# A change to a kernel

A Trainium2 kernel in raw Bass. Each change is traced through the code before it is run; then its result is given, and at the end why.

## The inputs

From the reference program:

~~~python
D_MODEL = 1024
BATCH = 1
SEQ = 1024
DEPTH = 1
DEC_BATCH = 8
DEC_SEQ = 4
PAST_LEN = 4096
PAGE_SIZE = 128
MLA_HEADS = 16
QK_NOPE = 64
QK_ROPE = 32
V_HEAD = 64
Q_LORA = 384
KV_LORA = 256
ROPE_THETA = 10000.0
Q_BLOCK = 128
ATTN_SCALE = (QK_NOPE + QK_ROPE) ** -0.5
SSM_EXPAND = 2
D_INNER = SSM_EXPAND * D_MODEL
SSM_HEADDIM = 64
SSM_HEADS = D_INNER // SSM_HEADDIM
SSM_GROUPS = 4
SSM_STATE = 128
CONV_WIDTH = 4
CONV_DIM = D_INNER + 2 * SSM_GROUPS * SSM_STATE
SSD_CHUNK = 256
D_FF = ((8 * D_MODEL // 3 + 255) // 256) * 256
ALPHA = (2.0 * DEPTH) ** 0.25
BETA = (8.0 * DEPTH) ** -0.25
IN_SPLITS = (Q_LORA, KV_LORA, QK_ROPE, D_INNER, CONV_DIM, SSM_HEADS, 2 * D_MODEL)
IN_OFFSETS = tuple(sum(IN_SPLITS[:i + 1]) for i in range(len(IN_SPLITS) - 1))
D_IN_PROJ = sum(IN_SPLITS)
kernel_name = "hybrid_mla_ssd_gated_deepnorm_step"
~~~

The reference program's inputs, by name, type and shape:

~~~text
x_prompt: float32 [1, 1024, 1024]
x_sample: float32 [8, 4, 1024]
cache_ckv: float32 [1, 320, 128, 256]
cache_kpe: float32 [1, 320, 128, 32]
state_ssm: float32 [1, 8, 32, 64, 128]
state_conv: float32 [1, 8, 3, 3072]
page_table: int32 [8, 32]
w_in: float32 [1, 1024, 7872]
b_gate: float32 [1, 2048]
q_norm_g: float32 [1, 384]
kv_norm_g: float32 [1, 256]
w_uq: float32 [1, 384, 1536]
w_ukv: float32 [1, 256, 2048]
conv_w: float32 [1, 4, 3072]
conv_b: float32 [1, 3072]
dt_bias: float32 [1, 32]
a_log: float32 [1, 32]
d_skip: float32 [1, 32]
ssm_norm_g: float32 [1, 2048]
w_branch_a: float32 [1, 1024, 1024]
w_branch_b: float32 [1, 2048, 1024]
w_out: float32 [1, 1024, 1024]
ln1_g: float32 [1, 1024]
ln1_b: float32 [1, 1024]
w_ffn_gate: float32 [1, 1024, 2816]
w_ffn_up: float32 [1, 1024, 2816]
w_ffn_down: float32 [1, 2816, 1024]
ln2_g: float32 [1, 1024]
ln2_b: float32 [1, 1024]
~~~

## The kernel

This version passes the check below. Parts that the changes do not touch are left out, as marked.

~~~python
from contextlib import ExitStack, contextmanager
import math
import numpy as np
import concourse.bass as bass
from concourse import mybir
F32 = mybir.dt.float32
F32R = mybir.dt.float32r
BF16 = mybir.dt.bfloat16
I32 = mybir.dt.int32
ALU = mybir.AluOpType
ACT = mybir.ActivationFunctionType
AX = mybir.AxisListType.X
# ... lines 13 to 17 left out
HEADS, NOPE, ROPE, VH = 16, 64, 32, 64
# ... lines 19 to 37 left out
        self.sem, self.n, self.loops = sem, 0, []
# ... lines 39 to 43 left out
    def adds(self, by):
        self.n += by
        return by
    def next(self, by=1):
        self.n += by
        return self.value()
# ... lines 50 to 56 left out
def pairs(k, d):
    return {k[f"{n}{b}"]: v for n, v in d.items() for b in range(2)}
@contextmanager
def looped(eng, count, per):
    begun = {t: t.n for t in per}
    with eng.Fori(0, count) as i:
        for t, p in per.items():
            t.loops.append((i, p, t.n))
        yield i
    wrong = {t.sem.name: t.n - begun[t] for t, p in per.items() if t.n - begun[t] != p}
    assert not wrong, wrong
    for t, p in per.items():
        t.loops.pop()
        t.n += p * (count - 1)
# ... lines 71 to 75 left out
def constants():
# ... lines 77 to 99 left out
    for i in s:
        for t in range(i % NT, NT):
            c["newkeys"][t:HEADS * NT:NT, i // NT, i] = 0.0
# ... lines 103 to 114 left out
def build(nc, a, o, stop=99, debug=None):
    sems = {}
    taken = {"yt_full0": ("x_full0", 48), "yt_full1": ("x_full1", 32), "gt_full0": ("st_full", 48),
# ... lines 118 to 129 left out
             "inv_ready": ("e_ready", 32), "n_ready": ("dm_ready", 36),
# ... lines 131 to 133 left out
             "qk_hi": ("qn_hi", 3), "qk_lo": ("relu_ready", 36), "inv_done": ("cb_read", 36), "squares_added": ("bf_ready", 2), "tile_read": ("bt_read", 36), "uk_turned": ("norm_rooted", 2), "uk_ready": ("norm_inverted", 2), "lat_ready": ("norm_row", 6),
             "qlat_ready": ("norm_read", 6), "tok_ready": ("prod_ready", 32)}
    def sem(name):
        if name in taken:
            return sem(taken[name][0])
        if name not in sems:
            sems[name] = nc.alloc_semaphore(name)
        return sems[name]
    credit = {f"{name}{b}": by for name, by in (("keys_stored", 32), ("q_stored", 16), ("k_stored", 16),
# ... lines 143 to 145 left out
                                                ("s_read", 1), ("o_read", 1), ("pt_read", 1))
# ... lines 147 to 152 left out
    def scratch(name, shape):
        if debug is not None and name in debug:
# ... lines 155 to 197 left out
    d_q = scratch("d_q", [HEADS, QH, TOK])
    d_k = scratch("d_k", [HEADS, NOPE, SEQ])
    d_v = scratch("d_v", [HEADS, P, SEQ // P * VH])
# ... lines 201 to 204 left out
    d_att = scratch("d_att", [HEADS * VH, TOK])
# ... lines 206 to 307 left out
    QG = NB * HEADS
    HT = HEADS * NT
# ... lines 310 to 312 left out
    wkv = ar("wkv", [P, 2, HEADS * P])
# ... lines 314 to 335 left out
    olat = ar("olat", [P, 2, HEADS, NS])
    oats = ar("oats", [P, HEADS // 2, NS])
    qb, kb, vb = [], [], []
    ar = Arena(low)
    for pp in range(2):
        qk = ar if pp else Arena(base)
        qb.append([qk(f"qb{pp}{h}", [QH, SEQ]) for h in range(2)])
        kb.append([qk(f"kb{pp}{h}", [QH, SEQ]) for h in range(2)])
        if pp == 1:
            at_split = ar.at
            assert ar.at + 4 * SEQ * 4 <= at_wkv
            ar = Arena(at_kvt)
        vb.append([ar(f"vb{pp}{h}", [P, SEQ // P, VH]) for h in range(2)])
    ident_b, after_b = ar("ident_b", [P, P], BF16), ar("after_b", [P, P], BF16)
    assert ar.at <= floor
    at_ukt = ar.at
    ukt = ar("ukt", [NOPE, HEADS, KL])
    qs = ar("qs", [NOPE, HEADS, NS])
    qps = ar("qps", [ROPE, HEADS, NS])
    assert ar.at <= at_kvt + 2 * NPG * P * 4
    ar = Arena(at_g)
    pr = [[ar(f"pr{G}{i}", [P, (4 * G + 4 - i // 2) * P]) for i in range(8)] for G in range(2)]
    ptb = [[ar(f"ptb{slot}{h}", [P, 512]) for h in range(2)] for slot in range(2)]
    att = ar("att", [P, SEQ])
    rowmax, negmax, rowsum, rowinv = (ar(n, [P, 16]) for n in ("rowmax", "negmax", "rowsum", "rowinv"))
    NQ = SEQ // P
    qkh, qkl = [], []
    for pp, homes in enumerate(((at_whi, at_ukt), (at_split, ar.at))):
        ars = [Arena(at) for at in homes]
        qkh.append([[ars[h](f"{t}h{pp}{h}", [QH, SEQ], F32R) for t in "qk"] for h in range(2)])
        qkl.append([[ars[h](f"{t}l{pp}{h}", [QH, SEQ], F32R) for t in "qk"] for h in range(2)])
    ar = Arena(low)
    yt = [ar(f"yt{b}", [P, TOK]) for b in range(2)]
    gt = [ar(f"gt{b}", [P, TOK]) for b in range(2)]
    yz = ar("yz", [P, 4, TOK])
    assert ar.at <= at_wkv
    ahi, alo = ar("ahi", [P, KT, TOK], F32R), ar("alo", [P, KT, TOK], F32R)
    mm = ar("mm", [P, KT, TOK])
    assert ar.at >= at_g
    assert ar.at + 3 * TOK * 4 <= at_prt
    srow, sq2, murow, rsrow = ar("srow", [P, TOK]), ar("sq2", [P, 2, TOK]), ar("murow", [P, TOK]), ar("rsrow", [P, TOK])
    stat, inv = ar("stat", [P, TOK // TS]), ar("inv", [P, TOK // TS])
    at_part = ar.at
    part, gnorm = ar("part", [P, TOK]), [rsrow, ar("gnorm1", [P, TOK])]
    ar = Arena(low)
    fhi, flo = ar("fhi", [P, 4, TOK], F32R), ar("flo", [P, 4, TOK], F32R)
    ar = Arena(at_part)
    gain, offset = ar("gain", [P, D_MODEL]), ar("offset", [P, D_MODEL])
    moments, halves = ar("moments", [P, 9, 2]), ar("halves", [P, 9, 2, 6])
    deviation, factor = ar("deviation", [P, 9]), ar("factor", [P, 9])
    sq4 = [sq2[:, 0], sq2[:, 1], srow[:, :], murow[:, :]]
    fg = [sq2[:, 0], sq2[:, 1]]
    ff = [srow, rsrow]
    ytok = [Arena(low + 34048 + b * 4096)(f"ytok{b}", [P, D_MODEL]) for b in range(9)]
    sqb = yz[:, :, :].rearrange("p a n -> p (a n)")[:, 0:KT * CH].rearrange("p (e n) -> p e n", n=CH)
# ... lines 391 to 397 stand in the diff
    def step_of(g, c):
        return 9 * g + c, (9 * g + c) % 2, (8 * g + c) % SETS if c < 8 else SETS, P if c < 8 else NS
    block = nc.Block()
    o_ckv = [o["ckv_prompt"][0, 0], o["ckv_sample"][0].rearrange("b t c -> (b t) c")]
    o_kpe = [o["kpe_prompt"][0, 0], o["kpe_sample"][0].rearrange("b t c -> (b t) c")]
    ctx = ExitStack()
    ctx.enter_context(block)
    @block.sync
    def _(sp):
        k = Counts()
        for name, by in credit.items():
            sp.sem_inc(sem(name), by)
        first = where["ones"][0] + where["ones"][1]
        sp.dma_start(cst[:, 0:first], a["table"][:, 0:first]).then_inc(sem("ident_full"), 16)
        unit = [0]
        def weights(pieces):
            s = unit[0] % RAW
            if unit[0] >= RAW:
                sp.wait_ge(sem("unit_split"), k["unit_split"].next())
            for view, src in pieces:
                sp.dma_start(view(raw[:, s]), src).then_inc(sem(f"raw_full{s}"), k[f"raw_full{s}"].adds(16))
            unit[0] += 1
        def columns(n):
            return lambda r: r.rearrange("p (k n) -> p k n", n=n)
        def tile_of(w, col, n=P):
            return w[:, bass.ds(col, n)].rearrange("(k p) n -> p k n", p=P)
        def x_tile(t):
            src = a["x_prompt"][0, t * P:(t + 1) * P, :] if t < 8 else a["x_sample"].rearrange("b t d -> (b t) d")
            sp.dma_start(xst[t % 4][0:src.shape[0], :], src).then_inc(sem(f"x_full{t % 4}"), k[f"x_full{t % 4}"].adds(16))
        weights([(columns(P), tile_of(w_in, C_KV))])
        for t in range(3):
            x_tile(t)
        weights([(columns(P), tile_of(w_in, C_KV + P))])
        x_tile(3)
        for name, at, n in (("b_gate", V_GATE, 16), ("q_norm_g", V_QN, 3), ("kv_norm_g", V_KVN, 2),
                            ("ssm_norm_g", V_SSM, 16), ("ln1_g", V_L1G, 8), ("ln1_b", V_L1B, 8),
                            ("ln2_g", V_L2G, 8), ("ln2_b", V_L2B, 8)):
            sp.dma_start(rows[at:at + n, :], a[name][0].rearrange("(n p) -> n p", p=P)).then_inc(sem("rows_full"), 16)
        sp.dma_start(drow[:, :], a["d_skip"][0].rearrange("(n p) -> n p", p=2)).then_inc(sem("rows_full"), 16)
        for t in range(4, 9):
            sp.wait_ge(sem("x_turned"), k["x_turned"].next())
            x_tile(t)
        def small_unit():
            def part(j):
                return lambda r: r.rearrange("p (k n) -> p k n", n=P)[:, :, 32 * j:32 * j + 32]
            weights([(part(0), tile_of(w_in, C_DT, 32)), (part(1), tile_of(w_in, C_DT, 32)),
                     (part(2), tile_of(w_in, C_PE, 32))] +
                    [(lambda r, h=h: part(3)(r)[:, :, 16 * h:16 * h + 16], tile_of(w_in, C_PE + 16 * (1 - h), 16)) for h in range(2)])
# ... lines 446 to 449 left out
        for j, (r0, r1) in enumerate(((0, R1), (R0, R2))):
            sp.dma_start(rope_t[r0:r1, j, :], a["rope"][j, r0:r1, :]).then_inc(sem("rope_full"), k["rope_full"].adds(16))
        with looped(sp, 2, {k["unit_split"]: 4} | {k[f"raw_full{s}"]: 16 for s in range(RAW)}) as i:
# ... lines 453 to 543 left out
        def rotary_keys(pp, name):
            for h in range(2):
                sp.dma_start(kb[pp][h][NOPE:QH, :], d_kr[:, 0:SEQ]).then_inc(sem(name), k[name].adds(16))
        def queries_keys(pp, pair, name):
            for h in range(2):
                for dst, src in ((qb[pp][h][:, :], one(d_q, pair * 2 + h)[:, 0:SEQ]), (kb[pp][h][0:NOPE, :], one(d_k, pair * 2 + h))):
                    sp.dma_start(dst, src).then_inc(sem(name), k[name].adds(16))
        def head_values(pp, pair):
            for h in range(2):
                sp.dma_start(vb[pp][h][:, :, :].rearrange("p a n -> p (a n)"), one(d_v, pair * 2 + h)).then_inc(sem(f"head_full{pp}"), k[f"head_full{pp}"].adds(16))
# ... lines 554 to 574 left out
        with looped(sp, HEADS // 4 - 1, {k["s_ready"]: 32, k["o_ready"]: 4} | pairs(k, {"head_full": 32, "qk_full": 64})) as i:
# ... lines 576 to 611 left out
        def features(d, row, units, att_g=None):
            for e in range(0, KT, 2):
                if att_g is not None and e in (0, 4):
# ... lines 615 to 629 left out
        with looped(sp, (NF - 1) // 2, {k["unit_split"]: 12} | {k[f"raw_full{s}"]: 48 for s in range(RAW)}) as i:
# ... lines 631 to 645 left out
    def _(pool):
# ... lines 647 to 651 left out
        def split(u, s, pieces=1):
# ... lines 653 to 657 left out
            pool.tensor_tensor(wlo[s][:, :], raw[:, u], whi[s][:, :].bitcast(F32), ALU.subtract).then_inc(sem("unit_split"), k["unit_split"].adds(1))
        for u in range(5):
            split(u % RAW, u % SPLIT)
        split(5 % RAW, 5 % SPLIT, 5)
        def split_units(first, end):
            turns, rest = divmod(end - first, RAW)
            if turns:
                with looped(pool, turns, {k["unit_split"]: 4, k["unit_hi"]: 4, k["unit_done"]: 4} |
                            {k[f"raw_full{s}"]: 16 for s in range(RAW)}):
                    for u in range(first, first + RAW):
                        split(u % RAW, u % SPLIT)
            for u in range(end - rest, end):
                split(u % RAW, u % SPLIT)
        def split_queries(u, s):
# ... lines 672 to 683 left out
            for first, n, dst, at in parts:
                last = pool.tensor_tensor(part(wlo, first, n)[:, :, :, dst], src[:, :, :, at], part(whi, first, n)[:, :, :, dst].bitcast(F32), ALU.subtract)
            last.then_inc(sem("unit_split"), k["unit_split"].adds(1))
        def split_keys_and_values(u, s):
# ... lines 688 to 695 left out
            for j in range(2):
                last = pool.tensor_tensor(lo[:, j], src[:, j], hi[:, j].bitcast(F32), ALU.subtract)
            last.then_inc(sem("unit_split"), k["unit_split"].adds(1))
        for u in range(6, 14):
            split_queries(u, u % SPLIT)
        for u in range(14, 18):
            split_keys_and_values(u, u % SPLIT)
        split_units(18, UNITS[2] + NCONV + 2)
        if stop < 4:
            return
        def ssm_scale(g, c):
            _, b, l, n = step_of(g, c)
            pool.wait_ge(sem("xd_ready"), k["xd_ready"].next())
            pool.tensor_tensor(s_xe[b][0:n], s_xd[b][0:n], dte[0:n, c, g * HG:(g + 1) * HG].unsqueeze(2).broadcast_to([n, HG, SP_]),
                               ALU.mult).then_inc(sem("xe_ready"), k["xe_ready"].adds(1))
        thirds_done = [0]
        def third():
            t = thirds_done[0]
            thirds_done[0] += 1
            if t % 3 == 0 and 3 <= t < THIRDS - 3:
                u = UNITS[2] + NCONV + t // 3 + 1
                split(u % RAW, u % SPLIT)
        pool.wait_ge(sem("prep_read"), 3)
        for i in range(LEAD):
            if i == 3:
                ssm_scale(0, 0)
            third()
        for g in range(SG):
            for c in range(8):
                ssm_scale(g, c + 1)
                third()
                third()
            for q in range(8):
                if third_with(g, q):
                    third()
                if q == 5 and g < SG - 1:
                    ssm_scale(g + 1, 0)
        if stop < 5:
            return
        def cached(b, h, q):
            for dst, src in ((kvb[b], a["cache_ckv"][0]), (kpb[b], a["cache_kpe"][0])):
                pool.indirect_dma_start(
                    out=dst[:, h * NBK:(h + 1) * NBK, :].rearrange("p r c -> p (r c)"), out_offset=None,
                    in_=src.rearrange("n (j r) c -> (n j) (r c)", j=8),
                    in_offset=bass.IndirectOffsetOnAxis(ap=pgx[:, h, q:q + 1], axis=0)).then_inc(
                        sem(f"kv_full{b}{h}"), k[f"kv_full{b}{h}"].adds(16))
        def scale_probs(G, i):
            n = G * 8 + i
            length = (4 * G + 4 - i // 2) * P
# ... lines 745 to 754 stand in the diff
        for h in range(2):
            cached(0, h, 0)
        pool.wait_ge(sem("prompt_over"), 1)
        for q in range(1, NB):
            for h in range(2):
                if q >= 2:
                    pool.wait_ge(sem("kv_used"), k["kv_used"].next())
                cached(q % 2, h, q)
        if stop >= 7:
            split_units(74, TOTAL_UNITS)
    @block.tensor
    def _(pe):
        k = Counts()
        pe.wait_ge(sem("ident_full"), 16)
        split_tiles = [0]
        def tiles_split(n):
            if n > split_tiles[0]:
                pe.wait_ge(sem("x_split"), k["x_split"].next(n - split_tiles[0]))
                split_tiles[0] = n
        def turn_x(t):
            n = P if t < 8 else NS
            pe.wait_ge(sem(f"x_full{t % 4}"), k[f"x_full{t % 4}"].next(16))
            tiles_split(7 if t == 7 else t - 1)
            for j in range(KT):
                last = pe.transpose(x_banks(t)[:, j], xst[t % 4][0:n, j * P:(j + 1) * P], ident[0:n, 0:n])
            last.then_inc(sem("x_turned"), k["x_turned"].adds(1))
        def first_third(u, c):
            if c == 0:
                pe.wait_ge(sem("unit_split"), k["unit_split"].next())
            tiles_split((3, 6, 9)[c])
            for i in range(3 * KT):
                j, part = divmod(i, 3)
                w, x = ((whi, xhi), (whi, xlo), (wlo, xhi))[part]
                last = pe.matmul(ps[:, 3 * u + c, 0:CH], w[u][:, j * P:(j + 1) * P], x[:, j, c * CH:(c + 1) * CH], start=i == 0, stop=i == 3 * KT - 1)
            if c == 2:
                last.then_inc(sem("unit_done"), k["unit_done"].adds(1))
        for t in range(3):
            turn_x(t)
        first_third(0, 0)
        turn_x(3)
        turn_x(4)
        first_third(1, 0)
        turn_x(5)
        turn_x(6)
        first_third(0, 1)
        turn_x(7)
        turn_x(8)
        first_third(1, 1)
# ... lines 803 to 809 left out
        def products(b, hi, lo, xh, xl, kt, chunks, m=P, ready=None, between={}):
            n = 3 * kt
            for i in range(n):
# ... lines 813 to 818 left out
                for c, (at, width) in enumerate(chunks):
# ... lines 820 to 860 left out
        def query_pair(p):
            pe.wait_ge(sem("unit_split"), k["unit_split"].next())
            for part, at in enumerate((P, 0)):
# ... lines 864 to 881 left out
        def keys_and_values(s):
            pe.wait_ge(sem("unit_split"), k["unit_split"].next())
            hi, lo = whi[s % 2], wlo[s % 2]
            for half in range(2):
# ... lines 886 to 889 left out
                for t in range(4 * half, 4 * half + 4):
                    if t % 2 == 0 and s:
                        pe.wait_ge(sem("v_read"), k["v_read"].next())
                    for i in range(6):
                        j, part = divmod(i, 3)
# ... lines 895 to 959 left out
        def third():
            t = thirds_done[0]
            u, c = divmod(t, 3)
# ... lines 963 to 970 left out
            for i in range(3 * KT):
                j, part = divmod(i, 3)
# ... lines 973 to 1015 left out
        def ssm_samples(g):
# ... lines 1017 to 1030 left out
            for q in range(NB):
# ... lines 1032 to 1047 left out
                for j, (r, bank, at) in enumerate(UPD):
# ... lines 1049 to 1086 left out
        def scores(pp, G, i, whole=False):
            q, h, b = 4 * G + 3 - i // 2, i % 2, i % 2
            if G == 0 and i == 0 and not whole:
                pe.wait_ge(sem(f"head_full{pp}"), k[f"head_full{pp}"].next(32))
                pe.wait_ge(sem("qk_lo"), k["qk_lo"].next(4))
            first_bank = 2 * b + (i // 2 % 2 if G == 0 else 0)
            pe.wait_ge(sem(f"s_read{b}"), k[f"s_read{b}"].held() - (1 if G == 0 and i >= 2 else 0))
            length = (q + 1) * P
            for c in range(0, length, 512):
                w = min(512, length - c)
                bank = ps[:, first_bank + c // 512, 0:w]
                if whole:
                    pe.matmul(bank, qb[pp][h][:, q * P:(q + 1) * P], kb[pp][h][:, c:c + w], start=True, stop=True)
                else:
                    (qh_, kh), (ql, kl) = qkh[pp][h], qkl[pp][h]
                    for part, (x, y) in enumerate(((qh_, kh), (qh_, kl), (ql, kh))):
# ... lines 1103 to 1107 left out
        def turn_probs(G, kb_):
            c0 = max(kb_ - 4 * G, 0)
            if kb_ >= 4 * G:
                pe.wait_ge(sem("n_ready"), k["n_ready"].next(2))
# ... lines 1112 to 1126 left out
        def later_rows(pp, final=False):
            for i in range(8):
                scores(pp, 1, i, final)
                if i % 2 == 0:
                    turn_probs(0, 3 - i // 2)
                    if i:
                        weigh(pp, 0, 4 - i // 2)
                    elif not final:
                        weigh(1 - pp, 1, 0)
        def earlier_rows(pp, more=True):
            for i in range(8):
                if more:
                    scores(1 - pp, 0, i)
                turn_probs(1, 7 - i)
                if not more and stop >= 6:
                    turn_key_weights(i)
                if i:
                    weigh(pp, 1, 8 - i)
                else:
                    weigh(pp, 0, 0)
        def turn_key_weights(i):
            if i == 0:
                pe.wait_ge(sem("late_full"), k["late_full"].next(96))
                for b in range(2):
                    pe.wait_ge(sem(f"s_read{b}"), k[f"s_read{b}"].same())
# ... lines 1152 to 1157 left out
        per_two = {k["s_ready"]: 32, k["n_ready"]: 32, k["o_ready"]: 4} | {k["qk_lo"]: 8} | pairs(k, {"head_full": 32, "s_read": 16, "pt_read": 24,
# ... lines 1159 to 1166 left out
        later_rows(0, True)
        with looped(pe, HEADS // 4 - 1, per_two):
            earlier_rows(0)
            later_rows(1)
            earlier_rows(1)
            later_rows(0)
        earlier_rows(0)
        later_rows(1)
        earlier_rows(1, False)
# ... lines 1176 to 1181 left out
        for j in range(2):
            for h in range(HEADS):
# ... lines 1184 to 1188 left out
        def turn_keys(b, i, first=False):
# ... lines 1190 to 1195 left out
            for r in range(4):
                if i < 2:
                    src = kpb[b][:, 16 * i + 4 * r:16 * i + 4 * r + 4, :].rearrange("p r c -> p (r c)")
                else:
                    g, j = divmod(i - 2, 2)
# ... lines 1201 to 1247 left out
        def sequence(b, more):
            key_scores(b)
            turns = iter(range(18))
            def turn_some(n):
                for _ in range(n if more else 0):
# ... lines 1253 to 1256 left out
            for r, n in enumerate((2, 3, 3, 3)):
# ... lines 1258 to 1261 left out
        with looped(pe, NB // 2 - 1, {k[n]: v for n, v in (("cur_ready", 10), ("keys_turned4", 36), ("scores_ready", 8), ("new_ready", 2),
# ... lines 1263 to 1275 left out
        for h in range(HEADS):
# ... lines 1277 to 1336 left out
        def unit_third(u, c, ready=None):
# ... lines 1338 to 1341 left out
            for i in range(3 * KT):
                j, part = divmod(i, 3)
# ... lines 1344 to 1399 left out
        with looped(pe, (NF - 1) // 2, {k["unit_split"]: 12, k["unit_done"]: 12, k["res_half"]: 12, k["f_split"]: 4,
# ... lines 1401 to 1405 left out
        def last_half(i, s):
            n = P if i < 8 else NS
            at, bank = slice(i * P, i * P + n), (6, 0, 2, 4)[i % 4]
            for m in range(6):
                j, part = divmod(m, 3)
# ... lines 1411 to 1433 left out
    def _(act):
# ... lines 1435 to 1492 left out
        for s in range(4):
            for half, b in enumerate((0, 1)):
# ... lines 1495 to 1552 left out
        def third_out():
            u, c = divmod(thirds_done[0], 3)
# ... lines 1555 to 1593 left out
            rows_ = lambda d: d.rearrange("h p n -> (h p) n")[g * 512:(g + 1) * 512, :].rearrange("(j p) n -> p j n", p=P)
            act.dma_start(rows_(o["ssm_prompt"][0, 0]), stout[:, :, :]).then_inc(sem("st_stored"), k["st_stored"].adds(16))
            for q in range(NB):
                if third_with(g, q):
                    third_out()
                if q < NB - 1:
                    old_state(g, q + 1)
                act.wait_ge(sem("new_out"), k["new_out"].next())
                act.dma_start(rows_(o["ssm_sample"][0, q]), s_new[q % NEWS][:, :, :]).then_inc(sem(f"new_stored{q % NEWS}"), k[f"new_stored{q % NEWS}"].adds(16))
                if q == 5 and g < SG - 1:
                    ssm_exps(g + 1, 0)
            y_store(g, 8)
        for i in range(LEAD):
            if i == 3:
                ssm_exps(0, 0)
            third_out()
        for g in range(SG):
            for c in range(8):
                ssm_exps(g, c + 1)
                third_out()
                y_store(g, c)
                third_out()
                if g == c == 0:
                    act.wait_ge(sem("crow_ready"), k["crow_ready"].next(6))
                    act.dma_start(o["conv_prompt"][0, 0], crow[0:3, :]).then_inc(sem("stored"), k["stored"].adds(16))
                    act.dma_start(o["conv_sample"][0].rearrange("b t c -> (b t) c"), crow[3:27, :]).then_inc(sem("stored"), k["stored"].adds(16))
            ssm_samples(g)
        if stop < 5:
            return
        def probs(G, i):
            n, b = G * 8 + i, i % 2
            length = (4 * G + 4 - i // 2) * P
            act.wait_ge(sem("m_ready"), k["m_ready"].next())
            first_bank = 2 * b + (i // 2 % 2 if G == 0 else 0)
            src = ps[:, first_bank:first_bank + 2, :].rearrange("p a n -> p (a n)")[:, 0:length] if G else ps[:, first_bank, 0:length]
            act.activation(pr[G][i][:, :], src, ACT.Exp, bias=negmax[:, n:n + 1],
                           accum_out=rowsum[:, n:n + 1]).then_inc(sem(f"s_read{b}"), k[f"s_read{b}"].adds(1))
        def turned(G, kb_):
            c0 = max(kb_ - 4 * G, 0)
            act.wait_ge(sem("t_ready1"), k["t_ready1"].next())
            act.activation(ptb[kb_ % 2][1][:, c0 * P:512], ps[:, 5, c0 * P:512], ACT.Copy).then_inc(sem("pt_read1"), k["pt_read1"].adds(1))
        def head_out(G, pair):
            act.wait_ge(sem("o_ready"), k["o_ready"].next())
            act.wait_ge(sem("att_stored"), k["att_stored"].same())
            act.activation(att[:, G * 512:(G + 1) * 512], ps[:, 6 + G, :], ACT.Copy).then_inc(sem(f"o_read{G}"), k[f"o_read{G}"].adds(1))
            act.wait_ge(sem(f"o_read{G}"), k[f"o_read{G}"].same())
            act.dma_start(d_att[bass.ds(pair * P, P), G * 512:(G + 1) * 512], att[:, G * 512:(G + 1) * 512]).then_inc(sem("att_stored"), k["att_stored"].adds(16))
        def upper_parts(pp, i):
            h, t = divmod(i, 2)
# ... lines 1643 to 1658 stand in the diff
                    probs(0, i)
                elif stop >= 6:
# ... lines 1661 to 1666 stand in the diff
        for i in range(8):
            probs(0, i)
        act.wait_ge(sem("stored"), k["stored"].same())
        act.wait_ge(sem("x_stored"), k["x_stored"].same())
        act.wait_ge(sem("st_stored"), k["st_stored"].same())
        for name in ("zo_stored", "so_stored", "y_stored"):
            for b in range(2):
                act.wait_ge(sem(f"{name}{b}"), k[f"{name}{b}"].same())
        for l in range(NEWS):
# ... lines 1676 to 1690 stand in the diff
            act.wait_ge(sem("lat_ready"), k["lat_ready"].next())
            for j in range(2):
                act.activation(qall[:, :, j, :].rearrange("p b (h t) -> p b h t", t=NT),
                               ps[:, j, :].rearrange("p (h b t) -> p b h t", h=HEADS, t=NT), ACT.Copy).then_inc(sem("qlat_ready"), k["qlat_ready"].adds(1))
        act.wait_ge(sem("att_stored"), k["att_stored"].same())
        act.sem_inc(sem("prompt_over"), 1)
        if stop < 6:
            return
        def keys_out(i):
            act.wait_ge(sem("keys_turned4"), k["keys_turned4"].next())
            k["keys_turned4"].n += 1
            dst = kpt[:, 0:4, :] if i == 0 else kvt[:, 0, 2 * i - 4:2 * i, :]
            act.activation(dst, ps[:, 4 + i % 3, :].rearrange("p (r n) -> p r n", n=P), ACT.Copy).then_inc(sem("keys_read0"), k["keys_read0"].adds(1))
        def sequence(more):
            for i in (0, 2) if more else ():
                keys_out(i)
            act.wait_ge(sem("max_ready"), k["max_ready"].next())
            act.activation(prb[0:HT, NBK, 0:NS], snew[:, :], ACT.Exp, bias=nmax[0:HT, :],
                           accum_out=rowsum5[0:HT, 4:5]).then_inc(sem("probs_ready"), k["probs_ready"].adds(1))
            for c in range(4):
                act.activation(prb[:, 4 * c:4 * c + 4, :].rearrange("p r n -> p (r n)"), ps[:, c, :], ACT.Exp, bias=nmax[:, :],
                               accum_out=rowsum5[:, c:c + 1]).then_inc(sem("probs_ready"), k["probs_ready"].adds(1))
            for i in (4, 6) if more else ():
                keys_out(i)
            k["weights_turned"].n += 3
            for c in (2, 3):
                act.wait_ge(sem("weights_turned"), k["weights_turned"].next())
                act.activation(prt[:, 4 * c:4 * c + 4, :].rearrange("p r n -> p (r n)"), ps[:, c, :], ACT.Copy).then_inc(sem("weights_read0"), k["weights_read0"].adds(1))
            for i in (8, 10, 12, 14, 16) if more else ():
                keys_out(i)
        for i in range(0, 18, 2):
            keys_out(i)
        with looped(act, NB // 2 - 1, {k["keys_turned4"]: 36, k["keys_read0"]: 18, k["max_ready"]: 2, k["probs_ready"]: 10,
                                       k["weights_turned"]: 10, k["weights_read0"]: 4}):
            sequence(True)
            sequence(True)
        sequence(True)
        sequence(False)
        def store_samples():
            act.wait_ge(sem("oats_ready"), k["oats_ready"].next())
            act.dma_start(d_att[:, SEQ:TOK].rearrange("(j p) n -> p j n", p=P), oats[:, :, :]).then_inc(sem("stored"), k["stored"].adds(16))
            act.wait_ge(sem("stored"), k["stored"].same())
            act.sem_inc(sem("samples_over"), 1)
        if stop < 7:
            store_samples()
            return
        for g in range(4):
            for j in range(4):
# ... lines 1739 to 1817 left out
        with looped(act, (NF - 1) // 2, {k["unit_done"]: 12, k["f_hi"]: 4, k["res_free0"]: 4, k["res_free1"]: 12}):
# ... lines 1819 to 1828 left out
    def _(dve):
        k = Counts()
        for t in range(9):
            dve.wait_ge(sem("x_hi"), k["x_hi"].next())
            at = slice(t * P, t * P + (P if t < 8 else NS))
            dve.tensor_tensor(xlo[:, :, at], x_banks(t), xhi[:, :, at].bitcast(F32), ALU.subtract).then_inc(sem("x_split"), k["x_split"].adds(1))
# ... lines 1835 to 1855 left out
        def lower(name, t, lo, hi, n):
            for j in range(n):
                dve.wait_ge(sem(f"{name}_hi"), k[f"{name}_hi"].next())
                dve.tensor_tensor(lo[:, j], t[:, j], hi[:, j].bitcast(F32), ALU.subtract).then_inc(sem(f"{name}_split"), k[f"{name}_split"].adds(1))
# ... lines 1860 to 1921 left out
        for s in range(4):
            for name in (("q_stored0", "q_stored1") if s == 0 else ("keys_stored0", "keys_stored1") if s == 1 else (f"v_stored{s % 2}",)):
                dve.wait_ge(sem(name), k[name].same() if s < 2 else 32)
            for v, bank in enumerate(VBANK):
# ... lines 1926 to 2001 left out
        def decay_sums():
# ... lines 2003 to 2008 left out
            dve.tensor_tensor(dte[:, 0:8], ps[:, 6, 0:256].rearrange("p (a h) -> p a h", h=SH), acs[:, 0:8], ALU.subtract).then_inc(step.sem, step.adds(1))
            dve.wait_ge(step.sem, step.same())
            dve.tensor_tensor(dte[0:NS, 8], ps[0:NS, 6, 256:288], acs[0:NS, 8], ALU.subtract).then_inc(sem("ends_ready"), k["ends_ready"].adds(1))
# ... lines 2012 to 2024 left out
        def ssm_prep(g, c):
# ... lines 2026 to 2028 left out
            dve.tensor_tensor(s_g[b][0:n, :, 0:n], s_a[l][0:n, :, 0:n], wide(acs, n), ALU.subtract).then_inc(sem("dm_ready"), k["dm_ready"].adds(1))
# ... lines 2030 to 2092 left out
                    ssm_decays(g + 1, 0)
            dve.wait_ge(sem("off_done"), k["off_done"].next(8))
            ssm_y(g, 8)
        def conv_rows(i):
            dve.wait_ge(sem("crow_turned"), k["crow_turned"].next())
            dve.tensor_copy(crow[:, i * 512:(i + 1) * 512], ps[0:27, 6 + i % 2, :]).then_inc(sem("crow_ready"), k["crow_ready"].adds(1))
        dve.wait_ge(sem("prep_read"), k["prep_read"].next(3))
        ssm_prep(0, 0)
        for i in range(2):
            conv_rows(i)
        ssm_decays(0, 0)
        for i in range(2, 6):
            conv_rows(i)
        for g in range(SG):
            for c in range(8):
                ssm_prep(g, c + 1)
                ssm_decays(g, c + 1)
                dve.wait_ge(sem("y_ready"), k["y_ready"].next())
                ssm_y(g, c)
                ssm_state(g, c)
            ssm_samples(g)
        if stop < 5:
            return
        dve.wait_ge(sem("unit_done"), 74)
        dve.tensor_copy(ident_b[:, :], ident).then_inc(sem("bf_ready"), k["bf_ready"].adds(1))
        dve.tensor_copy(after_b[:, :], const("after")).then_inc(sem("bf_ready"), k["bf_ready"].adds(1))
        def page_rows():
            dve.memset(krs[:, :], 0.0).then_inc(sem("pads_ready"), k["pads_ready"].adds(1))
            dve.memset(kts[:, :], 0.0).then_inc(sem("pads_ready"), k["pads_ready"].adds(1))
            dve.wait_ge(sem("pages_full"), k["pages_full"].next(16 * NB))
            dve.tensor_copy(pgf[:, 0], pgi[:, :]).then_inc(step.sem, step.adds(1))
            dve.wait_ge(step.sem, step.same())
            dve.tensor_scalar(pgf[:, 0], pgf[:, 0], 8.0, const("eighth"), ALU.mult, ALU.add).then_inc(step.sem, step.adds(1))
            dve.wait_ge(step.sem, step.same())
            dve.tensor_scalar(pgf[:, 1], pgf[:, 0], 1.0, None, ALU.add).then_inc(step.sem, step.adds(1))
            dve.wait_ge(step.sem, step.same())
            dve.tensor_copy(pgx[:, :, :], pgf[:, :, :]).then_inc(sem("index_ready"), k["index_ready"].adds(1))
        def row_max(G, i):
            n = G * 8 + i
            length = (4 * G + 4 - i // 2) * P
            first_bank = 2 * (i % 2) + (i // 2 % 2 if G == 0 else 0)
            src = ps[:, first_bank:first_bank + 2, :].rearrange("p a n -> p (a n)")[:, 0:length] if G else ps[:, first_bank, 0:length]
            dve.wait_ge(sem("s_ready"), k["s_ready"].next())
            dve.tensor_reduce(negmax[:, n:n + 1], src, AX, ALU.max, negate=True).then_inc(sem("m_ready"), k["m_ready"].adds(1))
        def row_inverse(G, i):
            n = G * 8 + i
            dve.wait_ge(sem(f"s_read{i % 2}"), k[f"s_read{i % 2}"].next())
            dve.reciprocal(rowinv[:, n:n + 1], rowsum[:, n:n + 1]).then_inc(sem("inv_ready"), k["inv_ready"].adds(1))
        def turned(G, kb_):
# ... lines 2142 to 2159 stand in the diff
                    row_max(0, i)
                if more or i == 0:
                    row_inverse(*((0, i - 1) if i else (1, 7)))
                turned(1, 7 - i)
        for i in range(8):
# ... lines 2165 to 2180 stand in the diff
        dve.wait_ge(sem("late_full"), k["late_full"].next(96))
        for b in range(2):
            dve.memset(qcur[b][:, 2:6, :], 0.0).then_inc(step.sem, step.adds(1))
        dve.memset(mx5[:, :], -1e30).then_inc(step.sem, step.adds(1))
        dve.memset(rowsum5[:, :], 0.0).then_inc(step.sem, step.adds(1))
        dve.wait_ge(sem("prompt_over"), 1)
        dve.memset(prb[:, NBK, :], 0.0).then_inc(step.sem, step.adds(1))
        dve.wait_ge(step.sem, step.same())
        for r in range(4):
            dve.tensor_copy(qall[32 * r:32 * r + 32, :, 2, :].rearrange("p b (h t) -> p b h t", t=NT),
                            qps[:, :, :].rearrange("p h (b t) -> p b h t", t=NT)).then_inc(step.sem, step.adds(1))
        dve.wait_ge(step.sem, step.same())
        dve.wait_ge(sem("qlat_ready"), k["qlat_ready"].next(2))
        def queries(b, q):
            for r in range(4):
                at = slice(32 * r, 32 * r + 32)
                dve.tensor_copy(qcur[b][at, 2 + r, :], qall[at, bass.ds(q, 1), 2, :].rearrange("p b n -> p (b n)")).then_inc(sem("cur_ready"), k["cur_ready"].adds(1))
            dve.tensor_copy(qcur[b][:, 0:2, :].rearrange("p a n -> p (a n)"),
                            qall[:, bass.ds(q, 1), 0:2, :].rearrange("p b a n -> p (b a n)")).then_inc(sem("cur_ready"), k["cur_ready"].adds(1))
        def keys_out(i):
            k["keys_turned4"].n += 1
            dve.wait_ge(sem("keys_turned4"), k["keys_turned4"].next())
            dst = kpt[:, 4:8, :] if i == 1 else kvt[:, 1, 2 * i - 6:2 * i - 2, :]
            dve.tensor_copy(dst, ps[:, 4 + i % 3, :].rearrange("p (r n) -> p r n", n=P)).then_inc(sem("keys_read1"), k["keys_read1"].adds(1))
        def gated(j0, j1):
            for j in range(j0, j1):
                dve.wait_ge(sem(f"yt_full{j % 2}"), k[f"yt_full{j % 2}"].next(32))
                dve.tensor_tensor(yz[:, j], yt[j % 2][:, :], gt[j % 2][:, :], ALU.mult).then_inc(sem(f"yt_free{j % 2}"), k[f"yt_free{j % 2}"].adds(1))
        def sequence(b, q, more):
            dve.wait_ge(sem("scores_ready"), k["scores_ready"].next())
            dve.tensor_reduce(mx5[:, 0:1], ps[:, 0, :], AX, ALU.max).then_inc(step.sem, step.adds(1))
            dve.wait_ge(sem("new_ready"), k["new_ready"].next())
            dve.tensor_tensor(snew[:, :], ps[0:HT, 7, KL:KL + NS], const("newkeys")[0:HT, bass.ds(q * NS, NS)], ALU.add).then_inc(step.sem, step.adds(1))
            dve.wait_ge(step.sem, step.same())
            dve.tensor_reduce(mx5[0:HT, 4:5], snew[:, :], AX, ALU.max).then_inc(step.sem, step.adds(1))
            for c in range(1, 4):
                dve.wait_ge(sem("scores_ready"), k["scores_ready"].next())
                dve.tensor_reduce(mx5[:, c:c + 1], ps[:, c, :], AX, ALU.max).then_inc(step.sem, step.adds(1))
            dve.wait_ge(step.sem, step.same())
            dve.tensor_reduce(nrow[:, :], mx5[:, :], AX, ALU.max, negate=True).then_inc(step.sem, step.adds(1))
            dve.wait_ge(step.sem, step.same())
            dve.tensor_copy(nshift[0:64, :], nrow[64:128, :]).then_inc(step.sem, step.adds(1))
            dve.wait_ge(step.sem, step.same())
            dve.tensor_tensor(nmax[0:64, :], nrow[0:64, :], nshift[0:64, :], ALU.min).then_inc(step.sem, step.adds(1))
            dve.wait_ge(step.sem, step.same())
            dve.tensor_copy(nmax[64:128, :], nmax[0:64, :]).then_inc(sem("max_ready"), k["max_ready"].adds(1))
            for i in (1, 3, 5) if more else ():
                keys_out(i)
# ... lines 2229 to 2233 left out
            if more:
                queries(1 - b, q + 1)
            for i in (7, 9, 11, 13) if more else ():
                keys_out(i)
            if not more and stop >= 7:
# ... lines 2239 to 2246 left out
            for i in (15, 17) if more else ():
# ... lines 2248 to 2251 left out
        with looped(dve, NB // 2 - 1, {k[n]: v for n, v in (("cur_ready", 10), ("keys_turned4", 36), ("keys_read1", 18), ("scores_ready", 8),
# ... lines 2253 to 2280 left out
        def group_lo(g, j0, j1):
            for j in range(j0, j1):
                dve.wait_ge(sem("g_hi"), k["g_hi"].next())
                dve.wait_ge(sem(f"yt_free{j % 2}"), k[f"yt_free{j % 2}"].same())
                dve.scalar_tensor_tensor(out=alo[:, 4 * (g % 2) + j], in0=yz[:, j], scalar=vecs[:, V_SSM + 4 * g + j:V_SSM + 4 * g + j + 1],
                                         in1=ahi[:, 4 * (g % 2) + j].bitcast(F32), op0=ALU.mult, op1=ALU.subtract).then_inc(sem("g_split"), k["g_split"].adds(1))
        def att_lo(g, j0):
            for j in range(j0, j0 + 2):
                dve.wait_ge(sem("g_hi"), k["g_hi"].next())
                dve.wait_ge(sem(f"yt_full{j % 2}"), k[f"yt_full{j % 2}"].next(16))
                dve.tensor_tensor(alo[:, 4 * g + j], yt[j % 2][:, :], ahi[:, 4 * g + j].bitcast(F32), ALU.subtract).then_inc(sem(f"yt_free{j % 2}"), k[f"yt_free{j % 2}"].adds(1))
        def merged_lo(e0, e1):
            for e in range(e0, e1):
                dve.wait_ge(sem("g_hi"), k["g_hi"].next())
                dve.tensor_tensor(alo[:, e], mm[:, e], ahi[:, e].bitcast(F32), ALU.subtract).then_inc(sem("g_split"), k["g_split"].adds(1))
# ... lines 2296 to 2387 left out
        def centre(c):
            dve.wait_ge(sem("mu_ready"), k["mu_ready"].next())
            dve.wait_ge(sem("srow_ready"), k["srow_ready"].same())
            for h in range(2):
                part = mm[:, 4 * h:4 * h + 4, third(c)]
                dve.tensor_tensor(part, part, murow[:, third(c)].unsqueeze(1).broadcast_to([P, 4, CH]), ALU.subtract).then_inc(sem("centred"), k["centred"].adds(1))
# ... lines 2394 to 2405 left out
        def split_third(c):
            dve.wait_ge(sem("row_read"), k["row_read"].next())
            dve.wait_ge(sem("centred"), k["centred"].same())
            for e in range(KT + 1):
                if e < KT:
                    scale(e, V_L1G, c)
                if e:
                    dve.wait_ge(sem("g_hi"), k["g_hi"].next())
                    dve.scalar_tensor_tensor(out=alo[:, e - 1, third(c)], in0=mm[:, e - 1, third(c)], scalar=vecs[:, V_L1B + e - 1:V_L1B + e],
                                             in1=ahi[:, e - 1, third(c)].bitcast(F32), op0=ALU.add, op1=ALU.subtract).then_inc(sem("g_split"), k["g_split"].adds(1))
# ... lines 2416 to 2435 left out
        def low_part(v, j):
            dve.wait_ge(sem("f_hi"), k["f_hi"].next())
            dve.tensor_tensor(flo[:, 2 * v + j], ff[j][:, :], fhi[:, 2 * v + j].bitcast(F32), ALU.subtract).then_inc(sem("f_split"), k["f_split"].adds(1))
# ... lines 2439 to 2460 left out
        with looped(dve, (NF - 1) // 2, {k["unit_done"]: 12, k["res_half"]: 12, k["f_hi"]: 4, k["f_split"]: 4,
# ... lines 2462 to 2469 left out
        def normed(i):
# ... lines 2471 to 2478 left out
            dve.scalar_tensor_tensor(out=ytok[i][0:n, :], in0=ps[0:n, bank:bank + 2, :].rearrange("p a n -> p (a n)"), scalar=moments[0:n, i, 0:1],
                                     in1=gain[0:n, :], op0=ALU.subtract, op1=ALU.mult).then_inc(sem("tile_read"), k["tile_read"].adds(1))
# ... lines 2481 to 2507 left out
~~~

## The check

Each version is built for the chip and then run in the instruction-level simulator with its race detector on. The run must end, and the outputs must be finite and agree with the reference within bounds. A version can fail by a data race, a semaphore race, a deadlock, NaN or inf, wrong values, a read of memory that it has not written, or a refusal by the build. The simulator fills memory that was never written with NaN and refuses most reads of bytes that still belong to an earlier tile.

## Change 1, to the kernel above

~~~diff
--- before.py
+++ after.py
@@ -391,7 +391,7 @@
     NF = FF // 256
     def third_with(g, q):
         return g < SG - 1 or q < 8 - LEAD
-    SPLITS = (1, 2, 3, 5)
+    SPLITS = (3, 4, 5, 6)
     def bank_of(t):
         bank = (0, 1, 2, 5, 7, 1)[t] if t < LEAD else t % 2
         return bank, f"third_free{min(bank, 2)}"
@@ -745,10 +745,21 @@
             pool.wait_ge(sem("inv_ready"), k["inv_ready"].next())
             pool.tensor_tensor(pr[G][i][:, :], pr[G][i][:, :], rowinv[:, n:n + 1].broadcast_to([P, length]),
                                ALU.mult).then_inc(sem("n_ready"), k["n_ready"].adds(1))
-        with looped(pool, HEADS // 2, {k["inv_ready"]: 16, k["n_ready"]: 16}):
-            for G in range(2):
+        def lower_parts(pp, i):
+            h, t = divmod(i, 2)
+            pool.wait_ge(sem("qk_hi"), k["qk_hi"].next())
+            pool.tensor_tensor(qkl[pp][h][t][:, :], (qb, kb)[t][pp][h][:, :], qkh[pp][h][t][:, :].bitcast(F32), ALU.subtract).then_inc(sem("qk_lo"), k["qk_lo"].adds(1))
+        def pair_rows(split_early=None, split_late=None):
+            for G, split_pp in enumerate((split_early, split_late)):
                 for i in range(8):
                     scale_probs(G, i)
+                    if split_pp is not None and i >= 4:
+                        lower_parts(split_pp, i - 4)
+        pair_rows(split_late=1)
+        with looped(pool, HEADS // 4 - 1, {k["inv_ready"]: 32, k["n_ready"]: 32, k["qk_hi"]: 8, k["qk_lo"]: 8}):
+            for pp in range(2):
+                pair_rows(split_early=pp)
+        pair_rows()
         pool.wait_ge(sem("index_ready"), k["index_ready"].next())
         pool.wait_ge(sem("s_ready"), HEADS * NQ)
         pool.wait_ge(sem("o_ready"), HEADS - 2)
@@ -1643,16 +1654,16 @@
             if i == 0:
                 act.wait_ge(sem(f"qk_full{pp}"), k[f"qk_full{pp}"].next(64))
             act.activation(qkh[pp][h][t][:, :], (qb, kb)[t][pp][h][:, :], ACT.Copy).then_inc(sem("qk_hi"), k["qk_hi"].adds(1))
-        def later_rows(pp, pair, final=False, more=True):
+        def later_rows(pair, final=False):
             for i in range(8):
                 probs(1, i)
                 if i % 2 == 0:
                     turned(0, 3 - i // 2)
                 if i == 1 and not final:
                     head_out(1, pair - 1)
-                if more and i in SPLITS:
-                    upper_parts(1 - pp, SPLITS.index(i))
-        def earlier_rows(pair, more=True):
+                if final and i in SPLITS:
+                    upper_parts(1, SPLITS.index(i))
+        def earlier_rows(pair, more=True, split=None):
             for i in range(8):
                 turned(1, 7 - i)
                 if more:
@@ -1661,6 +1672,8 @@
                     key_weights(i)
                 if i == 1:
                     head_out(0, pair)
+                if split is not None and i in SPLITS:
+                    upper_parts(split, SPLITS.index(i))
         def key_weights(i):
             act.wait_ge(sem("uk_turned"), k["uk_turned"].next())
             act.activation(ukt[:, 2 * i:2 * i + 2, :].rearrange("p h c -> p (h c)"), ps[0:NOPE, i % 4, :], ACT.Copy).then_inc(sem("uk_ready"), k["uk_ready"].adds(1))
@@ -1676,15 +1689,15 @@
             act.wait_ge(sem(f"new_stored{l}"), k[f"new_stored{l}"].same())
         act.sem_inc(sem("ssm_over"), 1)
         k["qk_full1"].n += 32
-        later_rows(0, 0, True)
+        later_rows(0, True)
         with looped(act, HEADS // 4 - 1, {k["m_ready"]: 32, k["t_ready1"]: 24, k["pt_read1"]: 24, k["o_ready"]: 4,
                                           k["att_stored"]: 64} | pairs(k, {"s_read": 16, "o_read": 2, "qk_full": 64}) | {k["qk_hi"]: 8}) as i:
-            earlier_rows(i * 2)
-            later_rows(1, i * 2 + 1)
-            earlier_rows(i * 2 + 1)
-            later_rows(0, i * 2 + 2)
+            earlier_rows(i * 2, split=0)
+            later_rows(i * 2 + 1)
+            earlier_rows(i * 2 + 1, split=1)
+            later_rows(i * 2 + 2)
         earlier_rows(HEADS // 2 - 2)
-        later_rows(1, HEADS // 2 - 1, more=False)
+        later_rows(HEADS // 2 - 1)
         earlier_rows(HEADS // 2 - 1, False)
         head_out(1, HEADS // 2 - 1)
         if stop >= 6:
@@ -2142,18 +2155,12 @@
             c0 = max(kb_ - 4 * G, 0)
             dve.wait_ge(sem("t_ready0"), k["t_ready0"].next())
             dve.tensor_copy(ptb[kb_ % 2][0][:, c0 * P:512], ps[:, 4, c0 * P:512]).then_inc(sem("pt_read0"), k["pt_read0"].adds(1))
-        def lower_parts(pp, i):
-            h, t = divmod(i, 2)
-            dve.wait_ge(sem("qk_hi"), k["qk_hi"].next())
-            dve.tensor_tensor(qkl[pp][h][t][:, :], (qb, kb)[t][pp][h][:, :], qkh[pp][h][t][:, :].bitcast(F32), ALU.subtract).then_inc(sem("qk_lo"), k["qk_lo"].adds(1))
-        def later_rows(pp, more=True):
+        def later_rows():
             for i in range(8):
                 row_max(1, i)
                 row_inverse(*((1, i - 1) if i else (0, 7)))
                 if i % 2 == 0:
                     turned(0, 3 - i // 2)
-                if more and i - 1 in SPLITS:
-                    lower_parts(1 - pp, SPLITS.index(i - 1))
         def earlier_rows(more=True):
             for i in range(8):
                 if more:
@@ -2165,16 +2172,16 @@
             row_max(0, i)
             if i:
                 row_inverse(0, i - 1)
-        later_rows(0)
+        later_rows()
         page_rows()
         with looped(dve, HEADS // 4 - 1, {k["s_ready"]: 32, k["m_ready"]: 32, k["inv_ready"]: 32, k["t_ready0"]: 24,
-                                          k["pt_read0"]: 24, k["qk_hi"]: 8, k["qk_lo"]: 8} | pairs(k, {"s_read": 16})):
+                                          k["pt_read0"]: 24} | pairs(k, {"s_read": 16})):
             earlier_rows()
-            later_rows(1)
+            later_rows()
             earlier_rows()
-            later_rows(0)
+            later_rows()
         earlier_rows()
-        later_rows(1, False)
+        later_rows()
         earlier_rows(False)
         if stop < 6:
             return
~~~

### Trace

1. Hunks in order.
 - `SPLITS` goes from (1, 2, 3, 5) to (3, 4, 5, 6). It picks the row index at which ACT makes the high halves `qkh`.
 - Pool gains `lower_parts` (reads `qb`/`kb` and `qkh`, writes `qkl`, waits `qk_hi`, raises `qk_lo`) and `pair_rows`. Its loop of 8 trips becomes one pair, 3 trips of two pairs, and one pair.
 - ACT `later_rows` loses `pp` and `more`, and splits only when `final`. `earlier_rows` gains `split`.
 - ACT calls: `later_rows(0, True)`, then in the loop `earlier_rows(i * 2, split=0)` and `earlier_rows(i * 2 + 1, split=1)`.
 - DVE loses `lower_parts` and its calls. Its loop table loses `qk_hi` and `qk_lo`.

2. Do the loop totals on Pool balance? With HEADS = 16 the loop runs `HEADS // 4 - 1` = 3 trips of two pairs, so pairs are 1 + 6 + 1 = 8, as before. Each trip has 2 × 2 × 8 = 32 `scale_probs`, matching `inv_ready` 32 and `n_ready` 32. It has 2 × 4 = 8 `lower_parts`, matching 8 and 8. The assertion in `looped` holds.

3. Do the ACT totals balance? Splits per trip are 4 + 4 = 8, matching `{k["qk_hi"]: 8}`. `upper_parts` waits `qk_full{pp}` 64 at its i = 0 once per buffer per trip, matching 64. Over the kernel there are 4 + 24 = 28 high parts and 28 low parts, for pairs 1 to 7. Pair 0 uses `whole=True` and needs none. The counts agree.

4. Is each new Pool operand legal? `lower_parts` subtracts SBUF from SBUF and writes an F32R SBUF tile. Pool already does this in `split` with `wlo`, `raw` and `whi...bitcast(F32)`. All `qb`, `kb`, `qkh` and `qkl` are Arena tiles of [QH, SEQ], and no PSUM is touched. Nothing is refused here.

5. Can ACT's earlier split of buffer 0 overwrite halves still being read? Take trip 1, `earlier_rows(2, split=0)`. The previous contents are pair 2's, read by PE in `scores(0, 1, i)` at the end of trip 0. ACT has already passed `probs(1, 7)` of that pair, behind `m_ready`, behind DVE's `s_ready`, behind those matmuls. So the reads of `qkh[0]` and `qkl[0]` have ended. Pool writes `qkl` only after `qk_hi`, so the same chain covers it.

6. Does the reload of `qb`/`kb` still follow their readers? The SP lines of that loop are left out; their table shows `s_ready` 32 and `o_ready` 4. A pair's `s_ready` follows PE's wait for all four of its `qk_lo`, so a wait on `s_ready` would cover Pool's reads too. Whether SP issues pair 2's load before ACT now needs it, at i = 3 of `earlier_rows`, cannot be read.

7. Now the first handover, pair 0 to pair 1, which uses `pair_rows(split_late=1)`. Pool's order for G = 1 is: scale(1,0) to scale(1,4), low part 0, scale(1,5), low part 1, scale(1,6), low part 2, scale(1,7), low part 3. The last part, `kb` of head 1, stands behind scale(1,7) on Pool's queue.

8. What does scale(1,7) wait for? Its line is `pool.wait_ge(sem("inv_ready"), k["inv_ready"].next())`. It is the 16th of the phase, so it needs 16 increments above the base of 32.

9. Count DVE's `row_inverse` calls up to there. The prologue, `if i: row_inverse(0, i - 1)`, gives (0,0) to (0,6), which is 7. `later_rows()` gives (0,7) at i = 0 and (1,0) to (1,6) at i = 1 to 7, which is 8. The sum is 15. Then comes `page_rows()`, which calls none. The 16th, (1,7), is in the loop's first `earlier_rows()` at i = 0.

10. What precedes it on DVE? The printed order is `row_max(0, i)` under `if more`, then `row_inverse(*((0, i - 1) if i else (1, 7)))`. So `row_max(0, 0)` of pair 1 comes first, with `dve.wait_ge(sem("s_ready"), k["s_ready"].next())`. Pair 0 gave 16 values of `s_ready` (8 for G = 0, 8 for G = 1), and this wait needs the 17th.

11. Who gives the 17th? After `later_rows(0, True)` PE enters `earlier_rows(0)`, whose first act is `scores(1, 0, 0)` with `whole` False. That takes the branch `G == 0 and i == 0 and not whole` and runs `pe.wait_ge(sem("qk_lo"), k["qk_lo"].next(4))`. All four low parts of pair 1 must be finished before its matmuls. Pool has delivered at most three.

12. Does any other engine break the ring? ACT can issue all four high parts: at i = 3, 4, 5, 6 of `later_rows(0, True)` nothing ahead of them waits for pair 1's scores, so `qk_hi` is not what is short. ACT then reaches `earlier_rows`. `turned(1, 7)` there needs a PE transpose that comes after `scores(1, 0, 0)`, so ACT stops too. DVE no longer makes low parts. `qk_lo` has no other printed source, and `s_ready` has none but `scores`, whose total of 32 per two pairs fits 16 per pair. The starting credits printed for `s_read` add nothing to `inv_ready`, `qk_lo` or `s_ready`; part of that list is left out, but a surplus would contradict the exact one-for-one counts.

13. Could the aliased names leave a surplus? `inv_ready` sits on `e_ready` from 32, `qk_lo` on `relu_ready` from 36 and `qk_hi` on `qn_hi` from 3. These bases are those of the passing kernel, whose waits must match exactly for n to mean row n. No extra count appears.

14. The ring is therefore: Pool scale(1,7) needs DVE inverse(1,7); DVE stands at `row_max(0, 0)`, needing PE `scores(1, 0, 0)`; PE needs the fourth `qk_lo`; that stands behind Pool scale(1,7). In the earlier version the low parts were on DVE, the last one inside `later_rows` at i = 6, ahead of `row_max(0, 0)`. The ring is new.

15. Do the in-loop handovers share it? They use `split_early`, so low part 3 follows scale(0,7). Inverse (0,7) is issued in DVE `later_rows` at i = 0 after `row_max(1, 0)`, whose scores belong to the current pair and wait for no new `qk_lo`. Those close; only the `split_late=1` handover is caught.

16. Weighing: no race or bad value shows before this point; buffer reuse in steps 5 and 6 rests on `m_ready` and `s_ready`. The ring of step 14 depends on no timing, since each link is fixed queue order and an exact count. The forecast is that the run stops at the start of pair 1's scores with Pool, DVE and PE waiting on each other.

Verdict before the run: it deadlocks (chance of passing: 3 in 100).

### Result

The version deadlocked.

~~~text
DeadlockException: Deadlock detected!
simulate(): machine quiescent with 9 timeline(s) still parked — deadlock:
  Core 0: PE waits for PL, PL waits for DVE, DVE waits for PE.
  The program has branches, so an instruction said to be still to come may never run.
  Core 0: PE is stuck at I-21601 (FusedRegOps, just before kernel.py:1114): relu_ready (Sem175) is 39 and must be >= 40. PL I-1680 (TensorTensor, kernel.py:751) would add 1, but comes 1 instruction after I-1678, where PL is stuck; 8 more instructions would add to it.
  Core 0: PL is stuck at I-1678 (TensorTensor, kernel.py:746): e_ready (Sem172) is 47 and must be >= 48. DVE I-19760 (Reciprocal, kernel.py:2153) would add 1, but comes 2 instructions after I-19754, where DVE is stuck; 48 more instructions would add to it.
  Core 0: DVE is stuck at I-19754 (TensorReduce, kernel.py:2149): s_ready (Sem160) is 16 and must be >= 17. PE I-9624 (Matmult, kernel.py:1116) would add 1, but comes 4 instructions after I-21601, where PE is stuck; 47 more instructions would add to it.
  Core 0: SP is stuck at I-844 (DMACopy, kernel.py:553): o_ready (Sem161) is 0 and must be >= 2. PE I-9637 (Matmult, kernel.py:1134) would add 1, but comes 10 instructions after I-21601, where PE is stuck; 7 more instructions would add to it.
  Core 0: ACT is
~~~

## Trying a fix

Step 14 found this ring. Its fourth `qk_lo` is the `relu_ready` that stands at 39 of 40 (base 36 plus three), and scale(1,7) is Pool's stop at `e_ready` 47 of 48. The repair must put low part 3 ahead of scale(1,7). The ACT line is cut.

~~~diff
--- before.py
+++ after.py
@@ -754,6 +754,6 @@
                 for i in range(8):
                     scale_probs(G, i)
-                    if split_pp is not None and i >= 4:
-                        lower_parts(split_pp, i - 4)
+                    if split_pp is not None and i in SPLITS:
+                        lower_parts(split_pp, SPLITS.index(i))
         pair_rows(split_late=1)
         with looped(pool, HEADS // 4 - 1, {k["inv_ready"]: 32, k["n_ready"]: 32, k["qk_hi"]: 8, k["qk_lo"]: 8}):
~~~

Low part 3 now follows scale(1,6), whose inverse DVE makes at i = 7 of `later_rows`, before `row_max(0, 0)`. ACT raises `qk_hi` at the same indices without needing those rows scaled. There are still four parts per pair, so every total holds. The main risk is the left-out SP loop: ACT now needs pair 2's `qk_full0` one phase earlier, and a load placed behind the `o_ready` wait would lock again. The likely order puts it before. Chance of passing: 82 in 100.

The patched version passed the check.

The run confirms that the ring is gone and that the SP order, which the forecast guessed from left-out lines, did not lock this run; the patched version was not run on a chip. The patch cures the fault. All low parts stay on Pool, though each now goes ahead of one more row's scaling. The try says that the repair must put low part 3 ahead of scale(1,7). That is too strong: issuing `row_inverse(1, 7)` ahead of `row_max(0, 0)` on DVE would also break this ring, though no run tried it.

## Why change 1 failed

The rule is that an item on an in-order queue must not stand behind a wait whose increment depends on that item. It comes from code order and exact counts. The Trainium skill's hang guide names unsatisfiable semaphore waits as a cause of hangs, and its queue notes make Pool and DVE strict FIFO. Before the change, DVE's own order protected these lines. A chip would hang too (not run).

The trace in hindsight. Steps 7 to 12 decided it, and the message bears them out, except that its ACT line is cut, so what step 12 says of ACT rests on the printed code. The message's counts on `relu_ready` and `e_ready` settle step 13's question for those two names: neither has a surplus increment. Step 6 rested on left-out SP lines. The patched version, which leaves `SPLITS` and the ACT and DVE hunks alone, passed, so neither the in-loop handovers nor the reload timing of step 6 stopped that run. There low part 3 follows scale(0,6), so the order that step 15 traces, behind scale(0,7), was not itself reached by a run and rests on the printed code.

To carry over. When work that another engine waits for is moved behind a wait on a different queue, trace every moved item at each kind of handover (here the last item failed at the first handover): the increment it stands behind must be issued before its producer waits, even indirectly, for that item.
